# A change to a kernel

A Trainium2 kernel in raw Bass. Each change is traced through the code before it is run; then its result is given, and at the end why.

## The inputs

From the reference program:

~~~python
D_MODEL = 1024
BATCH = 1
SEQ = 256
DEPTH = 1
CTX_LEN = 256
GRID_W = 64
EPS = 1e-6
HG_HEADS = 4
HG_DK = 128
HG_DV = 128
HG_KDIM = HG_HEADS * HG_DK
HG_WIDTH = HG_HEADS * HG_DV
CHUNK = 32
HY_WIDTH = 512
HY_SHORT = 3
HY_EMB = 33
HY_FILTER_HIDDEN = 64
HY_FILTER_SCALE = 0.05
HY_DECAY_TARGET = 1e-2
HY_FAST_PCT = 0.3
HY_SLOW_PCT = 1.5
SPLIT_POINTS = (HG_KDIM, 2 * HG_KDIM, 3 * HG_KDIM, 3 * HG_KDIM + HG_WIDTH,
                3 * HG_KDIM + 2 * HG_WIDTH, 3 * HG_KDIM + 2 * HG_WIDTH + 3 * HY_WIDTH)
IN_WIDTH = 3 * HG_KDIM + 2 * HG_WIDTH + 3 * HY_WIDTH + 2 * D_MODEL
N_GROUPS = 4
EXPERTS_PER_GROUP = 8
TOP_K = 2
D_EXPERT = 512
F32 = jnp.float32
DEPTH_2 = 2
N_EVEN = (DEPTH_2 + 1) // 2
N_ODD = DEPTH_2 // 2
M_HEADS = 4
M_HEAD_DIM = D_MODEL // M_HEADS
M_WIDTH = M_HEADS * M_HEAD_DIM
M_CHUNK = 128
M_CONV = 3
P_WINDOWS = (2, 4, 8, 16)
P_GROUPS = len(P_WINDOWS)
P_GROUP_DIM = D_MODEL // P_GROUPS
P_WIDTH = P_GROUPS * P_GROUP_DIM
N_GATE = 4 * M_HEADS
def setup_inputs(seed=0):
    out = dict(first_inputs(seed))
    for name, value in second_inputs(seed + 1).items():
        if name != "x":
            out[name + "_2"] = value
    return out
def setup_inputs(seed=0):
    import zlib
    import numpy as np
    out = dict(_drawn_inputs(seed))
    spreads = {}
    factors = {'ctx': 7.865,
     'c_ctx': 8.0,
     'ada_b': 2.954,
     'norm1_g': 3.154,
     'hgrn_lb': 4.976,
     'hgrn_norm_g': 6.464,
     'hy_conv_b': 8.0,
     'hy_filt_b1': 3.851,
     'hy_filt_freq1': 5.291,
     'hy_filt_freq2': 6.272,
     'moe_router_g_b': 8.0,
     'moe_router_e_b': 4.723,
     'b_mod_2': 2.702,
     'g_pre_2': 3.625,
     'g_post_2': 6.809,
     'ab_mnorm_2': 8.0,
     'ab_pool_scale_2': 8.0,
     'c_sink_2': 64.0}
    for name, (base, spread) in spreads.items():
        noise = np.random.default_rng([zlib.crc32(name.encode()), seed]).standard_normal(out[name].shape)
        drawn = base * np.exp(spread * noise) if base else spread * noise
        out[name] = __import__('jax').numpy.asarray(drawn.astype(out[name].dtype))
    for name, factor in factors.items():
        out[name] = (out[name] * factor).astype(out[name].dtype)
    return out
~~~

## The kernel

This version passes the check below. Parts that the changes do not touch are left out, as marked.

~~~python
import functools
from contextlib import ExitStack
import numpy as np
import concourse.bass as bass
from concourse import mybir
F32 = mybir.dt.float32
I32 = mybir.dt.int32
ALU = mybir.AluOpType
ACT = mybir.ActivationFunctionType
AXX = mybir.AxisListType.X
P = 128
D = 1024
DT = D // P
T = 256
# ... lines 15 to 32 left out
_COLS = [("ada_b", 48), ("n1g", 8), ("n2g", 8), ("fng", 8), ("lb", 16), ("hng", 1), ("cw", 36), ("cb", 12),
         ("hyd", 4), ("bm2", 48), ("gpre", 16), ("gpost", 16), ("acv", 48), ("mng", 8), ("psc", 8), ("gb", 1), ("lane", 1)]
# ... lines 35 to 113 left out
def layout(inputs):
# ... lines 115 to 125 left out
    vectors = {"ada_b": i["ada_b"], "n1g": i["norm1_g"], "n2g": i["norm2_g"], "fng": i["final_norm_g"], "lb": i["hgrn_lb"],
               "hng": i["hgrn_norm_g"], "cw": i["hy_conv_w"], "cb": i["hy_conv_b"], "hyd": i["hy_d"], "bm2": i["b_mod_2"],
               "gpre": i["g_pre_2"], "gpost": i["g_post_2"], "acv": i["ab_conv_2"], "mng": i["ab_mnorm_2"],
               "psc": i["ab_pool_scale_2"], "gb": gb, "lane": np.tile(np.arange(NX, dtype=np.float32), P // NX)}
    a = shape_constants()
    a["vecs"] = np.concatenate([cols(vectors[n]) for n, _ in _COLS], 1)
# ... lines 132 to 159 left out
class Arena:
    def __init__(self, tensor, words):
        self.tensor, self.words, self.at = tensor, words, 0
    def mark(self):
        return self.at
    def to(self, mark):
        self.at = mark
# ... lines 167 to 179 left out
def build(nc, d, out):
    ctx = ExitStack()
    with ctx:
# ... lines 183 to 193 left out
        mod2 = sb("mod2", [P, 48, 2])
# ... lines 195 to 197 left out
        H = sb("H", [P, DT, T2])
# ... lines 199 to 207 left out
        WORK = 33300
        work = sb("work", [P, WORK])
        f_slot = [work[:, WORK - (3 + i) * SLOT // 2:WORK - (2 + i) * SLOT // 2] for i in range(4)]
        ar = Arena(work, WORK)
        bank = [ctx.enter_context(nc.psum_tensor(f"bank{i}", [P, 512], F32)) for i in range(8)]
        def vec(name, a=0, b=None):
            at, w = COL[name]
            return vecs[:, at + a:at + (w if b is None else b)]
        N_EARLY = 4
        early_slot = [work[:, WORK - (i + 1) * SLOT:WORK - i * SLOT] for i in range(N_EARLY)]
# ... lines 218 to 221 left out
        sq_ready, sumsq_done, std_done, rinv_done, rstd_mm = sem("sq_ready"), sem("sumsq_done"), sem("std_done"), sem("rinv_done"), sem("rstd_mm")
        scaled, hmod = sem("scaled"), sem("hmod")
# ... lines 224 to 242 left out
        def plan(src, steps=1, held=1):
            s = min(range(RING), key=lambda s: slot_until[s][0])
            slot_turns[s] += 1
            chunks.append((src, s, slot_turns[s], slot_until[s][1]))
# ... lines 247 to 249 left out
        def plan_early(src, i):
            slot_turns[RING + i] += 1
            chunks.append((src, RING + i, slot_turns[RING + i], early_last[i]))
# ... lines 253 to 286 left out
        for src in second:
            plan(src)
# ... lines 289 to 296 left out
        def chunk_wait(pe, c):
            _, s, turns, _ = chunks[c]
            pe.wait_ge(slot_filled[s], 16 * turns)
        def slot_k(c, k, a, b):
            return slot_ap(chunks[c][1])[:, k * 512 + a:k * 512 + b]
        def slot_w(c, k, a, b):
            return slot_ap(chunks[c][1])[:, k * 1024 + a:k * 1024 + b]
        def load_chunk(sp, c):
            src, s, _, displaced = chunks[c]
            if displaced is not None:
# ... lines 307 to 320 stand in the diff
                if k == DT - 1:
                    mm.then_inc(sumsq_done, 1)
        def norm_spread_pe(pe, n):
            u = norm_use["pe"]
            norm_use["pe"] += 1
            q = n // 4
            pe.wait_ge(rinv_done, u + 1)
            for j in range(4):
                mm = nc.tensor.matmul(bank[NORM_BANK[u]][:, j * q:(j + 1) * q], bc(ident[:, 32 * j:32 * j + 1], [P, P]), rstd[:, u % 2, 0:q],
                                      start=True, stop=True, skip_group_check=True)
            mm.then_inc(rstd_mm, 1)
        def norm_pe(pe, src, n):
            norm_sum_pe(pe, src, n, range(DT))
            norm_spread_pe(pe, n)
        def squares_act(act, src, sq, s):
            for k in range(DT):
                nc.scalar.activation(sq[:, k, s], src[:, k, s], ACT.Square).then_inc(sq_ready, 1)
        def std_act(act, n):
# ... lines 339 to 341 left out
            nc.scalar.activation(rstd[:, u % 2, 0:n // 4], bank[NORM_BANK[u]][:, 0:n // 4], ACT.Sqrt, bias=epsc[:], scale=1.0 / D).then_inc(std_done, 1)
# ... lines 343 to 346 left out
        def norm_rows_dve(dve):
# ... lines 348 to 350 left out
            return bank[NORM_BANK[u]]
        mod_use = {"act": 0, "dve": 0}
        def coef_dve(chain, g, mod, at_scale, halves):
            for j in halves:
                chain.link(nc.vector.tensor_scalar(coef[:, j, :], mod[:, at_scale:at_scale + DT, j], 1.0, None, ALU.add))
                chain.link(nc.vector.tensor_tensor(coef[:, j, :], coef[:, j, :], g, ALU.mult))
        def modulate_dve(dve, halves):
            rows = norm_rows_dve(dve)
            for k in range(DT):
                for j in halves:
# ... lines 361 to 363 left out
                    nc.vector.scalar_tensor_tensor(out=H[:, k, s], in0=X[:, k, s], scalar=coef[:, j, k:k + 1],
                                                   in1=rows[:, at], op0=ALU.mult, op1=ALU.mult).then_inc(scaled, 1)
        def modulate_act(act, mod, at_shift, halves):
            for k in range(DT):
                for j in halves:
# ... lines 369 to 371 left out
                    nc.scalar.activation(H[:, k, s], H[:, k, s], ACT.Identity,
                                         bias=mod[:, at_shift + k, j:j + 1]).then_inc(hmod, 1)
        m0 = ar.mark()
# ... lines 375 to 379 left out
        m_first = ar.mark()
# ... lines 381 to 401 left out
        def loads_act(act):
            act.dma_start(cvec[:], d["cvec"]).then_inc(cvec_in, 16)
            for dst, src in ((zfeat[0:33, :], d["zfeat"]), (fw1[0:33, :], d["hy_filt_w1"]), (fcol[0:64, :], d["fcol"]),
                             (fw2[0:64, :], d["hy_filt_w2"]), (fw3[0:64, :], d["hy_filt_w3"])):
                act.dma_start(dst, src).then_inc(filt_in, 16)
# ... lines 407 to 430 left out
        def mod_step_dve(dve, m):
# ... lines 432 to 436 left out
            mod, b, at = (mod1, "ada_b", 4 * m) if m < 12 else (mod2, "bm2", 4 * (m - 12))
            nc.vector.tensor_tensor(mod[:, at:at + 4, :], bank[4][:, 0:P].rearrange("p (g r) -> p g r", r=32)[:, :, 0:2],
                                    bc(vec(b, at, at + 4).unsqueeze(2), [P, 4, 2]), ALU.add).then_inc(mcol_out, 1)
        def mod_pe(pe):
# ... lines 441 to 466 left out
            norm_sum_pe(pe, H, T2, range(DT))
# ... lines 468 to 472 left out
        def mod_act(act, chain):
# ... lines 474 to 483 left out
            squares_act(act, X, H, slice(0, T2))
# ... lines 485 to 490 left out
            for dst, src in SMALL:
                act.dma_start(dst, src).then_inc(small_in, 16)
# ... lines 493 to 497 left out
        def mod_dve(dve, chain):
# ... lines 499 to 523 left out
            lbv = vec("lb").rearrange("p (l n) -> p l n", l=2)
# ... lines 525 to 536 left out
            coef_dve(chain, vec("n1g"), mod1, 8, (0, 1))
# ... lines 538 to 549 left out
        m_gla = ar.mark()
# ... lines 551 to 565 left out
        def proj_first(pe, c, rhs, n, modulated, extra=None):
# ... lines 567 to 570 left out
            for k in range(DT):
                pe.wait_ge(hmod, modulated(k))
# ... lines 573 to 579 left out
        def proj_rows(pe, c, t, last, mid):
# ... lines 581 to 584 left out
            for k in range(DT):
                mm = nc.tensor.matmul(bank[i % NB][:], H[:, k, t * P:(t + 1) * P], slot_k(c, k, 0, 512), start=(k == 0), stop=(k == DT - 1))
# ... lines 587 to 596 left out
        def h_all(k):
            return H[:, k, :]
        def h_x(k):
            return H[:, k, 0:T]
# ... lines 601 to 645 left out
        m_ya = ar.mark()
# ... lines 647 to 735 left out
        def gla_act(act, chain):
# ... lines 737 to 743 left out
            def raw(n):
                b = next_tile(act)
                nc.scalar.copy(H[:, n, T:T2], b[:, 0:T]).then_inc(proj_out, 1)
# ... lines 747 to 782 left out
        def gla_dve(dve, chain):
# ... lines 784 to 849 left out
            for b in range(2):
# ... lines 851 to 854 left out
                chain.link(nc.vector.scalar_tensor_tensor(out=y, in0=bank[6 + b][:], scalar=vec("hng"), in1=r, op0=ALU.mult, op1=ALU.mult))
# ... lines 856 to 893 left out
        def hy_act(act, chain):
# ... lines 895 to 898 left out
            for n in range(8):
                nc.scalar.copy(hyp[:, n, 1:T + 1], H[:, n, T:T2]).then_inc(hy_raw, 1)
# ... lines 901 to 908 left out
        def hy_dve(dve, chain):
            nc.vector.memset(hyp, 0.0).then_inc(conv_done, 1)
            for n in range(12):
# ... lines 912 to 916 left out
                chain.link(nc.vector.tensor_scalar(u, hyp[:, n, 0:T], vec("cw", n, n + 1), vec("cb", n, n + 1), ALU.mult, ALU.add))
                chain.link(nc.vector.scalar_tensor_tensor(out=u, in0=hyp[:, n, 1:T + 1], scalar=vec("cw", 12 + n, 13 + n), in1=u, op0=ALU.mult, op1=ALU.add))
                chain.link(nc.vector.scalar_tensor_tensor(out=u, in0=hyp[:, n, 2:T + 2], scalar=vec("cw", 24 + n, 25 + n), in1=u, op0=ALU.mult, op1=ALU.add))
# ... lines 920 to 931 left out
            for j in range(4):
                dve.wait_ge(y_mm, j + 1)
                y = bank[4 + j][:, 0:T]
                chain.link(nc.vector.scalar_tensor_tensor(out=ybT[:, j, :], in0=hyu[:, j, :], scalar=vec("hyd", j, j + 1), in1=y, op0=ALU.mult, op1=ALU.add))
# ... lines 936 to 945 left out
        def merge_pe(pe):
            for c in (10, 11):
# ... lines 948 to 950 left out
                if c == 10:
                    norm_sum_pe(pe, H, T, range(DT), T)
# ... lines 953 to 979 left out
            norm_pe(pe, H, T)
        def merge_act(act, chain):
            act.dma_start(m_mask, d["m_mask"]).then_inc(mmask_in, 16)
            act.wait_ge(ctx2_in, 16)
            squares_act(act, X, H, slice(T, T2))
# ... lines 985 to 987 left out
            modulate_act(act, mod2, 0, (1,))
            for k in range(DT):
                act.wait_ge(x1_done, k + 1)
                nc.scalar.activation(H[:, k, 0:T], X[:, k, 0:T], ACT.Square).then_inc(sq_ready, 1)
            std_act(act, T)
        def merge_dve(dve, chain):
            coef_dve(chain, vec("gpre", 0, 8), mod2, 8, (1,))
# ... lines 995 to 1011 left out
        turns = {"pe_a": 0, "act_a": 0, "dve_a": 0, "pe_d": 0, "dve_d": 0, "raw_act": 0, "raw_dve": 0}
# ... lines 1013 to 1049 left out
        def weave(a, b, na, nb):
            live = [(a, na), (b, nb)]
            while live:
                for g, n in tuple(live):
                    for _ in range(n):
                        if next(g, "end") == "end":
# ... lines 1056 to 1058 left out
        def norm_sum_turn(pe, s):
            u = norm_use["pe"]
            b = a_turn(pe)
            for k in range(DT):
                pe.wait_ge(sq_ready, DT * (u - (u > WEIGHTED)) + k + 1)
                for j in range(4):
                    at = s.start + j * 64
                    mm = nc.tensor.matmul(b[32 * j:32 * j + 32, 0:64], ones[:, 0:32], H[:, k, at:at + 64], start=(k == 0), stop=(k == DT - 1), skip_group_check=True)
            mm.then_inc(a_mm, 1)
        def norm_spread_turn(pe):
            u = norm_use["pe"]
            norm_use["pe"] += 1
            pe.wait_ge(rinv_done, u + 1)
            b = d_turn(pe)
            for j in range(4):
                mm = nc.tensor.matmul(b[:, j * 64:(j + 1) * 64], bc(ident[:, 32 * j:32 * j + 1], [P, P]), rstd[:, u % 2, 0:64], start=True, stop=True, skip_group_check=True)
            mm.then_inc(d_mm, 1)
        def norm_std_turn(act):
            u = norm_use["act"]
            norm_use["act"] += 1
            b = a_take(act)
            nc.scalar.activation(rstd[:, u % 2, 0:64], b[:, 0:64], ACT.Sqrt, bias=epsc[:], scale=1.0 / D).then_inc(a_out, 1)
# ... lines 1081 to 1085 left out
        (g_neg, g_exp, w_arg, w_exp, mmask_in, raw_done, xa_done, xe_done, s_done, t2_done, cst_done, hn_done, o_mul, o_sq, o_std, z_mul,
         pads_ready, pm_done, yp_done, ym_done, x_new, pool_in) = (
            sem(n) for n in ("g_neg", "g_exp", "w_arg", "w_exp", "mmask_in", "raw_done", "xa_done", "xe_done", "s_done", "t2_done", "cst_done",
                             "hn_done", "o_mul", "o_sq", "o_std", "z_mul", "pads_ready", "pm_done", "yp_done", "ym_done", "x_new", "pool_in"))
# ... lines 1090 to 1092 left out
        Q, K, V, O, Z, PU, PG, OUT = (0, 1), (2, 3), (4, 5), (6, 7), (8, 9), (10, 11), (12, 13), (14, 15, 16, 17)
# ... lines 1094 to 1096 left out
        m_cst = ar.mark()
        def flat_tiles(ap, n, t):
            return ap.rearrange("p n t -> p (n t)")[:, 0:n * t].rearrange("p (n t) -> p n t", t=t)
        class Mixer:
            def __init__(self, hf, wide):
                self.hf, self.s, self.j = hf, (slice(T, T2) if hf == 0 else slice(0, T)), 1 - hf
                self.ym = ar.take(DT, T) if wide else H[:, :, 0:T]
                m = ar.mark()
                self.xe = ar.take(2, T)
                pairs = 2 if wide else 1
                self.qk = [ar.take(8, T) for _ in range(pairs)] * (2 // pairs)
                self.m_kv, self.m_kv_end = ar.mark() - 8 * T, ar.mark()
                self.va = [ar.take(TT, 2, MD + 1) for _ in range(pairs)] * (2 // pairs)
# ... lines 1110 to 1115 stand in the diff
                self.negM, self.gmask = ar.take(T), self.t1[:, 0, 0:T]
                self.ss, self.dn = ar.take(4), ar.take(2, 1)
                flat = self.kw.rearrange("p d t n -> p (d t n)")
                self.so, self.sz = flat[:, 0:512], flat[:, 512:1024]
                top = ar.mark()
# ... lines 1121 to 1126 left out
                if wide:
                    self.pool_w, self.pool_inv = ar.take(2 * NPOOL, MD), ar.take(NPOOL, T)
                    sil = ar.take(2, 512)
                    self.yo = self.qk[0]
                else:
                    assert ar.mark() <= end_raw
                    ar.to(top)
                    sil = self.pm.rearrange("p a b t -> p a (b t)")
                    self.yo = flat_tiles(self.pp, DT, T)
                self.sil = [sil[:, i, :] for i in range(2)]
                early = self.ym if wide else work[:, m_hn:m_hn + DT * T].rearrange("p (n t) -> p n t", t=T)
# ... lines 1138 to 1160 left out
        def f_src(i):
            n = next((n for n in F_AT if F_AT[n] in (i, i - 1)), None)
# ... lines 1163 to 1168 left out
        def f_load(act, i):
            to, src = f_src(i)
            act.dma_start(to, src).then_inc(f_in[i % NF], 16)
# ... lines 1172 to 1179 left out
            return slot_k(X_AT[n], k, a, b)
        def w_q(m, n, k, a, b):
            if m.hf == 0:
                return f_slot[(F_AT[n] + k // 8) % NF][:, (k % 8) * 256 + a:(k % 8) * 256 + b]
            return ring[:, chunks[X_AT[n]][1], k * 256 + a:k * 256 + b]
        def gates_pe(pe, m):
            b = a_turn(pe)
            for k in range(DT):
                pe.wait_ge(hmod, (2 + 3 * m.hf) * DT + k + 1)
                mm = nc.tensor.matmul(b[:, 0:T], gate_w[:, k, :], H[:, k, m.s], start=(k == 0), stop=(k == DT - 1))
            mm.then_inc(a_mm, 1)
        def tiles_pe(pe, m, n, split=True):
            w_wait(pe, m, n)
            for pair in range(2):
                b = a_turn(pe)
                for j in range(2):
                    at = (2 * pair + j) * P
                    for k in range(DT):
                        mm = nc.tensor.matmul(b[:, j * T:(j + 1) * T], w_k(m, n, k, at, at + P), H[:, k, m.s], start=(k == 0), stop=(k == DT - 1), skip_group_check=True)
                    if j == 0 and split:
                        yield
                mm.then_inc(a_mm, 1)
                if pair == 1:
                    w_done(m, n)
                yield
        def rows_pe(pe, m, n):
            w_wait(pe, m, n)
            for t in range(TT):
                b = a_turn(pe)
                at = m.s.start + t * P
                for k in range(DT):
                    mm = nc.tensor.matmul(b[:], H[:, k, at:at + P], w_k(m, n, k, 0, 512), start=(k == 0), stop=(k == DT - 1))
                    if k == 3:
                        yield
                mm.then_inc(a_mm, 1)
                if t == 1:
                    w_done(m, n)
                yield
        def gate_cols_pe(pe, m):
            pe.wait_ge(w_exp, m.hf + 1)
            b = d_turn(pe)
            for q, src in enumerate((m.gt[3], m.gt[5], m.gt[6], m.gt[7])):
                for c in range(TT):
                    mm = nc.tensor.transpose(b[:, (2 * q + c) * 64:(2 * q + c + 1) * 64], src[0:64, c * P:(c + 1) * P], ident[0:64, 0:64])
# ... lines 1224 to 1316 left out
        def norm_steps_pe(pe, m):
            norm_sum_turn(pe, m.s)
            yield
            norm_spread_turn(pe)
            yield
        def tiles_act(act, m, n, take, split=True):
            for pair in range(2):
                if split:
                    yield
                b = a_take(act)
                if pair == 1:
                    f_next(act, m, F_AT[n])
                take(act, m, b, pair)
                yield
        def raw_act(act, m, b, pair):
            i = turns["raw_act"]
            turns["raw_act"] += 1
# ... lines 1334 to 1337 left out
        def va_act(act, m, hp):
            for t in range(TT):
                yield
                b = a_take(act)
                if t == 1:
                    f_next(act, m, F_AT[V[hp]])
                if hp == 1:
                    act.wait_ge(hn_done, m.t2_no(1, 1, 1))
                nc.scalar.copy(m.va[hp][:, t, :, 0:MD], b[:].rearrange("p (h e) -> p h e", h=2)).then_inc(a_out, 1)
                yield
        def gate_in_act(act, m):
            b = a_take(act)
            nc.scalar.activation(m.gt[0], b[:, 0:T], ACT.Identity, bias=vec("gb")).then_inc(a_out, 1)
# ... lines 1351 to 1429 left out
        def pu_act(act, m, c, split=True):
            yield from tiles_act(act, m, PU[c], lambda act, m, b, pair: pp_act(act, m, b, 2 * c + pair), split)
        def pg_act(act, m, c, split=True):
            yield from tiles_act(act, m, PG[c], lambda act, m, b, pair: sil_act(act, m, b, 2 * c + pair), split)
        def out_act(act, m):
            for r in range(4):
# ... lines 1436 to 1442 left out
                halves = b[:].rearrange("p (j t) -> p j t", j=2)
                nc.scalar.activation(H[:, 2 * r:2 * r + 2, m.s], halves, ACT.Square).then_inc(sq_ready, 2)
                nc.scalar.copy(m.yo[:, 2 * r:2 * r + 2, :], halves).then_inc(a_out, 1)
                yield
        def post_act(act, m):
# ... lines 1448 to 1457 stand in the diff
                mod_use["act"] += 1
                act.wait_ge(scaled, mod_use["act"])
                nc.scalar.activation(H[:, k, m.s], H[:, k, m.s], ACT.Identity, bias=mod[:, at_shift + k, m.j:m.j + 1]).then_inc(hmod, 1)
            yield
        def conv_dve(dve, chain, m, c):
# ... lines 1463 to 1466 left out
            for j in range(2):
                n = 8 * part + 4 * hp + 2 * pair + j
                u, r = m.qk[hp][:, 4 * part + 2 * pair + j, :], m.raw[:, i % 2, j, :]
                chain.link(nc.vector.tensor_scalar(u, r[:, 0:T], vec("acv", n, n + 1), None, ALU.mult))
                chain.link(nc.vector.scalar_tensor_tensor(out=u, in0=r[:, 1:T + 1], scalar=vec("acv", 16 + n, 17 + n), in1=u, op0=ALU.mult, op1=ALU.add))
                ins = nc.vector.scalar_tensor_tensor(out=u, in0=r[:, 2:T + 2], scalar=vec("acv", 32 + n, 33 + n), in1=u, op0=ALU.mult, op1=ALU.add)
# ... lines 1473 to 1610 left out
        def heads_dve(dve, m, hp):
            for hl in range(2):
                b = d_take(dve)
                for j in range(2):
                    n = 4 * hp + 2 * hl + j
                    nc.vector.tensor_scalar(m.ym[:, n, :], b[:, j * T:(j + 1) * T], vec("mng", n, n + 1), None, ALU.mult).then_inc(ym_done, 1)
# ... lines 1617 to 1647 left out
        def pool_late_dve(dve, chain, m):
            no = turns["dve_a"]
            a_seen(NPOOL)
            for _ in range(8):
# ... lines 1652 to 1660 left out
        def mixed_group_dve(dve, m, g):
            b = d_take(dve)
            for j in range(2):
                n = 2 * g + j
                ins = nc.vector.tensor_scalar(m.yp[:, n, :], b[:, j * T:(j + 1) * T], vec("psc", n, n + 1), None, ALU.mult)
# ... lines 1666 to 1687 left out
        def post_dve2(dve, chain, m):
            L, V = chain.link, nc.vector
            norm_inv_turn(dve)
            L(V.tensor_tensor(gcoef[:, m.j, :], vec("gpost", 0, 8), mod2[:, 16:24, m.j], ALU.mult))
            yield
            rows = d_take(dve)
            scaled_to = {}
            for k in range(DT + 1):
                if k < DT:
                    V.scalar_tensor_tensor(out=m.yo[:, k, :], in0=m.yo[:, k, :], scalar=gcoef[:, m.j, k:k + 1], in1=rows[:, 0:T],
                                           op0=ALU.mult, op1=ALU.mult).then_inc(chain.s, 1)
                    chain.n += 1
                    scaled_to[k] = chain.n
                if k >= 1:
                    dve.wait_ge(chain.s, scaled_to[k - 1])
                    V.tensor_tensor(X[:, k - 1, m.s], X[:, k - 1, m.s], m.yo[:, k - 1, :], ALU.add).then_inc(x_new, 1)
            V.sem_inc(d_out, 1)
            yield
        def next_dve(dve, chain, m, g, mod, at_scale):
            coef_dve(chain, g, mod, at_scale, (m.j,))
            norm_inv_turn(dve)
            yield
            rows = d_take(dve)
            for k in range(DT):
                mod_use["dve"] += 1
                nc.vector.scalar_tensor_tensor(out=H[:, k, m.s], in0=X[:, k, m.s], scalar=coef[:, m.j, k:k + 1], in1=rows[:, 0:T],
                                               op0=ALU.mult, op1=ALU.mult).then_inc(scaled, 1)
            dve.wait_ge(scaled, mod_use["dve"])
            nc.vector.sem_inc(d_out, 1)
            yield
        ar.to(m_cst)
        mprev, mlast, mdec = ar.take(4), ar.take(4), ar.take(4)
        m_cst = ar.mark()
# ... lines 1721 to 1732 left out
        m_moe = ar.mark()
        tri = ar.take(P)
        member = ar.take(TT, NX)
        count = ar.take(1)
# ... lines 1737 to 1739 left out
        el, eq8, key8, oh1, oh2, tm8 = (ar.take(TT, 8) for _ in range(6))
# ... lines 1741 to 1748 left out
        def router_pe(pe):
            head = head_pe(pe)
            for k in range(DT):
                pe.wait_ge(hmod, 3 * DT + k + 1)
            for t in range(TT):
                for k in range(DT):
                    mm = nc.tensor.matmul(bank[0][:, 64 * t:64 * t + 36], H[:, k, t * P:(t + 1) * P], router_w[:, k, :], start=(k == 0), stop=(k == DT - 1))
                mm.then_inc(rt_mm, 1)
            for t in range(TT):
                for k in range(DT):
                    if t and k % 4 == 0:
                        pe.wait_ge(hrow_out, k // 4 + 1)
                    mm = nc.tensor.transpose(bank[2 + k // 4][:, (k % 4) * P:(k % 4 + 1) * P], H[:, k, t * P:(t + 1) * P], ident[:])
                    if k % 4 == 3:
                        mm.then_inc(hrow_mm, 1)
            next(head)
# ... lines 1765 to 1775 left out
            nc.tensor.matmul(bank[3][:, 0:NX], bc(vec("lane")[0:NX, :], [NX, P]), ranked[0:NX, :], start=True, stop=True, skip_group_check=True)
            nc.tensor.matmul(bank[3][:, NX:2 * NX], bc(key_col[0:NX, :], [NX, P]), ranked[0:NX, :],
                             start=True, stop=True, skip_group_check=True).then_inc(lane_mm, 1)
            next(head)
# ... lines 1780 to 1783 left out
            next(head)
# ... lines 1785 to 1791 left out
            for _ in head:
                pass
        def router_act(act, chain):
# ... lines 1795 to 1807 left out
            for _ in head:
                pass
        def router_dve(dve, chain):
            L = chain.link
            V = nc.vector
            coef_dve(chain, vec("n2g"), mod1, 32, (0,))
            modulate_dve(dve, (0,))
            ones_dve(mixers[0]).then_inc(pads_ready, 1)
            ck = vec("acv").rearrange("p (w n) -> p w n", w=3)[:, :, 8:16]
# ... lines 1817 to 1892 left out
        py = acc
        m_experts = ar.mark()
        extra = work[:, WORK - 2 * HALF:WORK].rearrange("p (s w) -> p s w", w=HALF)
# ... lines 1896 to 1899 left out
        for p, (_, experts) in enumerate(PASSES):
# ... lines 1901 to 1927 left out
        step_of = [n for n in range(6 * NPASS) for _ in range(PASSES[n // 6][1])]
        FILL_FOUR, FILL_TWO = (2, 2, 2, 2, 2, 2, 2, 1, 1), (0, 0, 0, 1, 0, 1, 0, 0, 0)
        def fill(body, p, i):
            for _ in range((FILL_FOUR if PASSES[p][1] == 4 else FILL_TWO)[i]):
                next(body, None)
        def start(body):
            for _ in range(4):
                next(body, None)
        def finish(body):
            for _ in body:
                pass
# ... lines 1939 to 1952 left out
        def moe_pe(pe):
# ... lines 1954 to 1957 left out
            after = counts()
# ... lines 1959 to 1963 left out
            assert counts() == after
        def moe_act(act, chain):
# ... lines 1966 to 1969 left out
            after, n_after = counts(), chain.n
# ... lines 1971 to 1975 left out
            assert counts() == after and chain.n == n_after
        def moe_dve(dve, chain):
# ... lines 1978 to 1981 left out
            after, n_after = counts(), chain.n
# ... lines 1983 to 1987 left out
            assert counts() == after and chain.n == n_after
# ... lines 1989 to 2015 left out
        def sparse_pe(pe, body):
# ... lines 2017 to 2026 left out
            def project(p, b, n, at):
                experts = PASSES[p][1]
                w = P // experts
                for half in range(2):
# ... lines 2031 to 2037 left out
                    if at + half < 3:
                        fill(body, p, at + half)
            def down(p, n):
                experts = PASSES[p][1]
                w = P // experts
                for half in range(2):
# ... lines 2044 to 2052 left out
                    fill(body, p, 5 + half)
            gather(0)
            start(body)
            for p in range(NPASS):
# ... lines 2057 to 2061 left out
                fill(body, p, 3)
# ... lines 2063 to 2066 left out
                fill(body, p, 4)
# ... lines 2068 to 2071 left out
                fill(body, p, 7)
                fill(body, p, 8)
            finish(body)
        def sparse_act(act, body):
# ... lines 2076 to 2079 left out
            start(body)
            for p in range(NPASS):
                fill(body, p, 0)
# ... lines 2083 to 2086 left out
                fill(body, p, 1)
                fill(body, p, 2)
# ... lines 2089 to 2091 left out
                fill(body, p, 3)
                act.wait_ge(phid_mm, p + 1)
                nc.scalar.copy(phid_t.rearrange("p f s -> p (f s)"), bank[0][:]).then_inc(phid_t_out, 1)
                fill(body, p, 4)
                fill(body, p, 5)
# ... lines 2097 to 2100 left out
                fill(body, p, 6)
                act.wait_ge(py_out, 2 * p + 2)
                act.dma_start(expert_rows[p * P:(p + 1) * P, :], py[:, p % 2, :]).then_inc(rows_stored[p % 2], 16)
                for i in (7, 8):
                    fill(body, p, i)
            finish(body)
# ... lines 2107 to 2109 left out
        def sparse_dve(dve, body, chain):
# ... lines 2111 to 2124 left out
            start(body)
            for p in range(NPASS):
                for i in (0, 1, 2):
                    fill(body, p, i)
# ... lines 2129 to 2135 left out
                fill(body, p, 3)
# ... lines 2137 to 2140 left out
                fill(body, p, 4)
                fill(body, p, 5)
# ... lines 2143 to 2148 left out
                fill(body, p, 6)
                for i in (7, 8):
                    fill(body, p, i)
            finish(body)
# ... lines 2153 to 2155 left out
        ar.to(m_moe)
        hid = ar.take(2, 4, T)
        sig = ar.take(2, 2, 512)
        ar.to(m_experts)
        mixers = [Mixer(0, False)]
# ... lines 2161 to 2166 stand in the diff
            yield from tiles_pe(pe, mixers[0], Q[0])
        def head_act(act):
            gate_in_act(act, mixers[0])
            for pair in range(2):
                b = a_take(act)
                if pair == 1:
                    f_next(act, mixers[0], F_AT[Q[0]])
                raw_act(act, mixers[0], b, pair)
                yield
        def body_pe(pe):
            m = mixers[0]
            yield from tiles_pe(pe, m, K[0])
            yield from rows_pe(pe, m, V[0])
            yield from gate_cols_pe(pe, m)
            for hp in range(2):
                if hp:
                    yield from tiles_pe(pe, m, Q[1])
                    yield from tiles_pe(pe, m, K[1])
                    yield from rows_pe(pe, m, V[1])
                yield from mlstm_pe(pe, m, 2 * hp)
                yield from mlstm_pe(pe, m, 2 * hp + 1)
                yield from rows_pe(pe, m, O[hp])
                yield from rows_pe(pe, m, Z[hp])
                yield from heads_pe(pe, m, hp)
            for c in range(2):
                yield from tiles_pe(pe, m, PU[c])
            yield
            yield from pool_pe(pe, m)
# ... lines 2195 to 2202 stand in the diff
            yield from tiles_act(act, m, K[0], raw_act)
            yield from va_act(act, m, 0)
            yield from gate_cols_act(act, m)
            for hp in range(2):
                if hp:
                    yield from tiles_act(act, m, Q[1], raw_act)
                    yield from tiles_act(act, m, K[1], raw_act)
                    yield from va_act(act, m, 1)
# ... lines 2211 to 2214 left out
                yield
            for c in range(2):
                yield from pu_act(act, m, c)
            for g in range(NPOOL + 1):
                yield
# ... lines 2220 to 2227 stand in the diff
        def body_dve(dve, chain):
            m = mixers[0]
            gates_in_dve(dve, chain, m)
            conv_dve(dve, chain, m, 0)
            yield
# ... lines 2233 to 2247 left out
            for hp in range(2):
                if hp:
# ... lines 2250 to 2254 left out
                    for _ in range(4):
# ... lines 2256 to 2258 left out
                yield from o_dve(dve, m, hp)
                yield from z_dve(dve, chain, m, hp)
                yield from heads_dve(dve, m, hp)
            pads_dve(m).then_inc(pads_ready, 1)
            yield from pool_late_dve(dve, chain, m)
# ... lines 2264 to 2271 stand in the diff
        def dense_sync(sp):
            def put(j, src):
                sp.dma_start(ring[:, moe_slots[j % RING], :], src).then_inc(dense_filled[j % RING], 16)
            put(0, expert_src(wg, 0))
            put(1, expert_src(wu, 0))
# ... lines 2277 to 2292 left out
        def dense_pe(pe):
            def filled(j, n):
                pe.wait_ge(dense_filled[j % RING], n)
            def narrow(slot, b0, signal):
                for f in range(4):
                    for k in range(DT):
                        mm = nc.tensor.matmul(bank[b0 + f // 2][:, (f % 2) * T:(f % 2) * T + T], ring[:, slot, k * 512 + f * P:k * 512 + (f + 1) * P],
                                              H[:, k, 0:T], start=(k == 0), stop=(k == DT - 1), skip_group_check=True)
# ... lines 2301 to 2384 left out
        rn_x, rn_h = rstd[:, (WEIGHTED - 1) % 2, 0:Q_TOK], rstd[:, WEIGHTED % 2, 0:Q_TOK]
        def last1_pe(pe):
            for j in range(DT):
                if j >= 4:
                    pe.wait_ge(accT_out, x_at[j - 4])
# ... lines 2390 to 2396 stand in the diff
                    mm = nc.tensor.matmul(bank[NORM_BANK[WEIGHTED]][32 * j:32 * j + 32, 0:Q_TOK], ones[:, 0:32], weighted_sq[:, k, j * Q_TOK:(j + 1) * Q_TOK],
                                          start=(k == 0), stop=(k == DT - 1), skip_group_check=True)
            mm.then_inc(sumsq_done, 1)
            norm_use["pe"] += 2
            pe.wait_ge(rinv_done, WEIGHTED + 1)
# ... lines 2402 to 2406 left out
        def last1_act(act):
            for k in range(DT):
                act.wait_ge(accT_out, x_at[k])
                nc.scalar.activation(H[:, k, 0:T], X[:, k, 0:T], ACT.Square).then_inc(sq_ready, 1)
# ... lines 2411 to 2414 left out
            for k in range(DT):
                mod_use["act"] += 1
                act.wait_ge(scaled, mod_use["act"])
                nc.scalar.activation(H[:, k, 0:T], H[:, k, 0:T], ACT.Identity, bias=mod2[:, k, 0:1]).then_inc(hmod, 1)
        def last1_dve(dve, chain):
# ... lines 2420 to 2424 left out
            coef_dve(chain, vec("gpre", 0, 8), mod2, 8, (0,))
            L(V.tensor_tensor(coef[:, 0, :], coef[:, 0, :], vec("fng"), ALU.mult))
            L(V.tensor_tensor(gcoef[:, 0, :], vec("fng"), vec("fng"), ALU.mult))
# ... lines 2428 to 2436 left out
            dve.wait_ge(rinv_done, WEIGHTED)
            dve.wait_ge(sumsq_done, STD_BEFORE[WEIGHTED])
            L(V.tensor_tensor(rn_h, bank[NORM_BANK[WEIGHTED]][:, 0:Q_TOK], rn_x, ALU.mult))
            V.tensor_tensor(rn_h, rn_h, rn_x, ALU.mult).then_inc(std2_in, 1)
            dve.wait_ge(std_done, STD_BEFORE[WEIGHTED])
# ... lines 2442 to 2444 left out
            dve.wait_ge(rstd_mm, STD_BEFORE[WEIGHTED] - 1)
            for k in range(DT):
                mod_use["dve"] += 1
                V.scalar_tensor_tensor(out=H[:, k, 0:T], in0=X[:, k, 0:T], scalar=coef[:, 0, k:k + 1], in1=H_ROWS[:, 0:T],
                                       op0=ALU.mult, op1=ALU.mult).then_inc(scaled, 1)
            dve.wait_ge(rstd_mm, STD_BEFORE[WEIGHTED])
            dve.wait_ge(scaled, mod_use["dve"])
            for k in range(DT):
                ins = V.scalar_tensor_tensor(out=X[:, k, 0:T], in0=X[:, k, 0:T], scalar=vec("fng", k, k + 1), in1=X_ROWS[:, 0:T],
# ... lines 2454 to 2456 left out
        yo = ar.take(DT, T)
# ... lines 2458 to 2463 left out
        m_att_end = mixers[1].m_kv
        assert ar.mark() <= m_att_end
        ar.to(m_att_end)
        ak = ar.take(2, T2)
        av = ar.take(4, AKV * AD)
        assert ar.mark() <= mixers[1].m_kv_end
# ... lines 2470 to 2475 stand in the diff
                    mm = nc.tensor.matmul(b[:, j * T:(j + 1) * T], slot_k(AT_C, k, j * P, (j + 1) * P), H[:, k, T:T2], start=(j + k == 0), stop=(k == DT - 1), skip_group_check=True)
                if j == 0:
                    yield
            mm.then_inc(a_mm, 1)
            yield
            b = a_turn(pe)
            for t in range(TT):
                for k in range(DT):
                    mm = nc.tensor.matmul(b[:, t * 256:(t + 1) * 256], H[:, k, T + t * P:T + (t + 1) * P], slot_k(AT_C, k, 256, 512), start=(t + k == 0), stop=(k == DT - 1), skip_group_check=True)
                if t == 0:
                    yield
            mm.then_inc(a_mm, 1)
            yield
        def keys_ctx_act(act):
            b = a_take(act)
            nc.scalar.copy(ak[:, :, T:T2], b[:].rearrange("p (n t) -> p n t", n=2)).then_inc(a_out, 1)
# ... lines 2492 to 2497 stand in the diff
        def mix_pe(pe):
            m = mixers[1]
# ... lines 2500 to 2508 stand in the diff
            finish(rows_pe(pe, m, Z[0]))
            finish(pool_pe(pe, m))
            finish(heads_pe(pe, m, 0))
            finish(tiles_pe(pe, m, Q[1]))
            finish(tiles_pe(pe, m, K[1]))
            finish(rows_pe(pe, m, V[1]))
            finish(weave(both(mlstm_pe(pe, m, 2), mlstm_pe(pe, m, 3)), both(tiles_pe(pe, m, PG[0], False), tiles_pe(pe, m, PG[1], False)), 3, 1))
            finish(rows_pe(pe, m, O[1]))
            finish(rows_pe(pe, m, Z[1]))
            out = out_pe(pe, m)
            next(out)
            next(out)
# ... lines 2521 to 2523 left out
            for _ in range(2):
                for _ in norm_steps_pe(pe, m):
                    next(kv)
        def mix_act(act, chain):
            m = mixers[1]
            wide_from.update(act_a=turns["act_a"])
            act.dma_start(m.pool_w, d["ab_pool_w_2"].rearrange("g (k p) n -> p (g k) n", p=P)).then_inc(pool_in, 16)
            act.dma_start(m.pool_inv, d["pool_inv"]).then_inc(pool_in, 16)
# ... lines 2532 to 2540 stand in the diff
            finish(z_act(act, m, 0))
            finish(tiles_act(act, m, Q[1], raw_act))
            finish(tiles_act(act, m, K[1], raw_act))
            finish(va_act(act, m, 1))
            finish(weave(both(mlstm_act(act, m, 2), mlstm_act(act, m, 3)), both(pg_act(act, m, 0, False), pg_act(act, m, 1, False)), 3, 1))
            finish(o_act(act, m, 1))
            finish(z_act(act, m, 1))
# ... lines 2548 to 2554 stand in the diff
            wide_from.update(dve_d=turns["dve_d"])
# ... lines 2556 to 2569 stand in the diff
            finish(o_dve(dve, m, 0))
            finish(z_dve(dve, chain, m, 0))
            finish(mixed_dve(dve, m))
            finish(heads_dve(dve, m, 0))
            for c in range(4):
                conv_dve(dve, chain, m, 4 + c)
# ... lines 2576 to 2581 left out
            finish(post_dve2(dve, chain, m))
            a_seen()
            finish(next_dve(dve, chain, m, vec("gpre", 8, 16), mod2, 32))
            a_seen()
        def post_dve(dve, chain, layer, both, at_out):
            L, V = chain.link, nc.vector
            n = T2 if both else T
            for j in range(1 + both):
                L(V.tensor_tensor(gcoef[:, j, :], vec("gpost", 8 * layer, 8 * layer + 8), mod2[:, 24 * layer + 16:24 * layer + 24, j], ALU.mult))
# ... lines 2591 to 2594 left out
            for k in range(DT + 1):
                if k < DT:
                    for j in range(1 + both):
                        s = slice(j * T, (j + 1) * T)
                        V.scalar_tensor_tensor(out=yo[:, k, s], in0=yo[:, k, s], scalar=gcoef[:, j, k:k + 1], in1=rows[:, s],
# ... lines 2600 to 2602 left out
                if k >= 1:
                    dve.wait_ge(chain.s, scaled_to[k - 1])
                    V.tensor_tensor(X[:, k - 1, 0:n], X[:, k - 1, 0:n], yo[:, k - 1, 0:n], ALU.add).then_inc(x_new, 1)
        rope_in, swap_mm, rope_done, amask_in = sem("rope_in"), sem("swap_mm"), sem("rope_done"), sem("amask_in")
        P13 = 48
        def in3_pe(pe):
            turned = [0]
            def turn(upto):
                while turned[0] < upto:
                    n = turned[0]
                    turned[0] += 1
                    src = ak[:, n, 0:T] if n < 2 else aq[:, n - 2, :]
# ... lines 2615 to 2619 left out
                    nc.tensor.matmul(bank[4 + n % 2][:, 0:T], swap, src, start=True, stop=True).then_inc(swap_mm, 1)
# ... lines 2621 to 2624 left out
            for k in range(DT):
                pe.wait_ge(hmod, 6 * DT + k + 1)
                for j in range(2):
                    mm = nc.tensor.matmul(bank[(i + j) % NB][:, 0:T], slot_k(c, k, j * P, (j + 1) * P), H[:, k, 0:T], start=(k == 0), stop=(k == DT - 1))
                    if k == DT - 1:
                        mm.then_inc(proj_mm, 1)
                for t in range(TT):
                    mm = nc.tensor.matmul(bank[(i + 2 + t) % NB][:, 0:256], H[:, k, t * P:(t + 1) * P], slot_k(c, k, 256, 512), start=(k == 0), stop=(k == DT - 1))
# ... lines 2633 to 2686 left out
        def att_pe(pe):
            for w in range(NW + 3):
                if w < NW:
                    i, t, m, _ = duo(w)
# ... lines 2691 to 2709 left out
                if w >= 3:
                    v = w - 3
                    i, t, m, _ = duo(v)
# ... lines 2713 to 2761 left out
        def out3_pe(pe):
            for n in range(2):
                c = AT_CO + n
                chunk_wait(pe, c)
                for j in range(4):
                    proj_tile(pe, c, j, lambda k: az[:, k, :], T, j == 3)
                    if 4 * n + j >= 2:
                        norm_sum_pe(pe, H, T, (4 * n + j - 2,))
            norm_sum_pe(pe, H, T, (DT - 2, DT - 1))
            norm_spread_pe(pe, T)
        def out3_act(act, chain):
            for n in range(DT):
                b = next_tile(act)
                nc.scalar.activation(H[:, n, 0:T], b[:, 0:T], ACT.Square).then_inc(sq_ready, 1)
                nc.scalar.copy(yo[:, n, 0:T], b[:, 0:T]).then_inc(proj_out, 1)
# ... lines 2777 to 2785 left out
        def _(act):
            chain = Chain(act, act_step)
            loads_act(act)
            for n, (_, f, _) in enumerate(RUN):
# ... lines 2790 to 2793 left out
        def _(dve):
            chain = Chain(dve, dve_step)
            for n, (_, _, f) in enumerate(RUN):
# ... lines 2797 to 2800 left out
        def _(pe):
            for n, (f, _, _) in enumerate(RUN):
# ... lines 2803 to 2806 left out
        def _(pool):
            rows_pool(pool)
        @block.sync
        def _(sp):
# ... lines 2811 to 2818 left out
            for k in range(DT):
                sp.wait_ge(x_new, 2 * DT + k + 1)
# ... lines 2821 to 2834 left out
~~~

## The check

Each version is built for the chip and then run in the instruction-level simulator with its race detector on. The run must end, and the outputs must be finite and agree with the reference within bounds. A version can fail by a data race, a semaphore race, a deadlock, NaN or inf, wrong values, a read of memory that it has not written, or a refusal by the build. The simulator fills memory that was never written with NaN and refuses most reads of bytes that still belong to an earlier tile. The race detector takes semaphore waits and drains, with what follows from them, as order. Queue order serves between TensorE's matmuls and transposes, except in the row-tile case below; on another engine it does not order a compute instruction's write after an earlier compute instruction's read, whatever the distance. It also counts as data races, when nothing orders them, two engines on one PSUM bank and 32-partition quadrant, reads included; two matmuls from different row tiles of one tiling mode into one bank and quadrant; and two Pool instructions in which different Q7 cores both read or both write the same 16 partitions, the cores being counted from each operand's start partition. A wait on an engine's compute instruction covers its earlier compute instructions. Most reads of SBUF or PSUM bytes last written under another tensor's name are refused, padding included.

## Change 1, to the kernel above

~~~diff
--- before.py
+++ after.py
@@ -307,14 +307,14 @@
                 sp.wait_ge(*last_use[displaced])
             sp.dma_start(slot_ap(s), src).then_inc(slot_filled[s], 16)
         norm_use = {"pe": 0, "act": 0, "dve": 0}
-        NORM_BANK = (7, 6, 1, None, None, 4, 5, None, None, 7)
-        WEIGHTED = 6
+        NORM_BANK = (7, 6, 1, 4, 5, None, None, None, None, 7)
+        WEIGHTED = 4
         STD_BEFORE = [sum(b is not None for b in NORM_BANK[:u + 1]) for u in range(len(NORM_BANK))]
-        def norm_sum_pe(pe, src, n, ks, lo=0):
+        def norm_sum_pe(pe, src, n, ks, lo=0, ahead=0):
             u = norm_use["pe"]
             q = n // 4
             for k in ks:
-                pe.wait_ge(sq_ready, DT * (u - (u > WEIGHTED)) + k + 1)
+                pe.wait_ge(sq_ready, DT * (u - (u > WEIGHTED)) + ahead + k + 1)
                 for j in range(4):
                     mm = nc.tensor.matmul(bank[NORM_BANK[u]][32 * j:32 * j + 32, 0:q], ones[:, 0:32], src[:, k, lo + j * q:lo + (j + 1) * q],
                                           start=(k == 0), stop=(k == DT - 1), skip_group_check=True)
@@ -1110,6 +1110,7 @@
                 m_hn = ar.mark()
                 self.hn = [ar.take(TT, 2 * MD) for _ in range(pairs)] * (2 // pairs)
                 self.kw = ar.take(2, TT, MD)
+                self.m_kw_end = ar.mark()
                 self.t1, self.t2 = ar.take(2, MD + 1), ar.take(2, MD + 1)
                 self.raw = ar.take(2, 2, T + 2)
                 end_raw = ar.mark()
@@ -1448,10 +1449,11 @@
             norm_std_turn(act)
             yield
             yield
-        def next_act(act, m, ready, count, mod, at_shift):
+        def next_squares_act(act, m, ready, count):
             for k in range(DT):
                 act.wait_ge(ready, count + k + 1)
                 nc.scalar.activation(H[:, k, m.s], X[:, k, m.s], ACT.Square).then_inc(sq_ready, 1)
+        def next_act(act, m, mod, at_shift):
             norm_std_turn(act)
             yield
             for k in range(DT):
@@ -2161,6 +2163,7 @@
         assert ar.at <= WORK - (2 + NF) * HALF, ar.at - WORK + (2 + NF) * HALF
         ar.to(m_cst)
         mixers.append(Mixer(1, True))
+        mixers[0].yo = work[:, mixers[1].m_kw_end - DT * T:mixers[1].m_kw_end].rearrange("p (n t) -> p n t", t=T)
         def head_pe(pe):
             gates_pe(pe, mixers[0])
             yield
@@ -2195,8 +2198,6 @@
             for c in range(2):
                 yield from tiles_pe(pe, m, PG[c])
             yield from out_pe(pe, m)
-            yield from norm_steps_pe(pe, m)
-            yield from norm_steps_pe(pe, m)
         def body_act(act, chain):
             m = mixers[0]
             gate_exp_act(act, chain, m)
@@ -2220,8 +2221,6 @@
             for c in range(2):
                 yield from pg_act(act, m, c)
             yield from out_act(act, m)
-            yield from post_act(act, m)
-            yield from next_act(act, m, x_new, 0, mod2, 24)
         def gates_in_dve(dve, chain, m):
             dve.wait_ge(a_out, a_seen())
             nc.vector.scalar_tensor_tensor(out=m.gt[1], in0=m.gt[0], scalar=-1.0, in1=m.gt[0], op0=ALU.mult, op1=ALU.min).then_inc(g_neg, 1)
@@ -2264,8 +2263,6 @@
             for c in range(2):
                 yield from pg_dve(dve, m, c)
             yield from out_dve(dve, m)
-            yield from post_dve2(dve, chain, m)
-            yield from next_dve(dve, chain, m, vec("gpre", 8, 16), mod2, 32)
         dense_filled = [sem(f"dense_filled{i}") for i in range(RING)]
         acc_out = sem("acc_out")
         acc_clear = sem("acc_clear")
@@ -2390,7 +2387,7 @@
                 for t in range(TT):
                     mm = nc.tensor.transpose(bank[j % 4][:, t * P:(t + 1) * P], acc[:, t, j * P:(j + 1) * P], ident[:])
                 mm.then_inc(accT_mm, 1)
-            norm_sum_pe(pe, H, T, range(DT))
+            norm_sum_pe(pe, H, T, range(DT), ahead=DT)
             for k in range(DT):
                 pe.wait_ge(accT_out, weighted_at[k])
                 for j in range(4):
@@ -2470,6 +2467,7 @@
         m_att_end = ar.mark()
         def kv_ctx_pe(pe):
             chunk_wait(pe, AT_C)
+            pe.wait_ge(hmod, 6 * DT)
             b = a_turn(pe)
             for j in range(2):
                 for k in range(DT):
@@ -2492,6 +2490,9 @@
         def values_ctx_act(act):
             b = a_take(act)
             nc.scalar.copy(av[:, 2:4, :], b[:].rearrange("p (t n) -> p t n", t=TT)).then_inc(a_out, 1)
+        def step_on(body, n):
+            for _ in range(n):
+                next(body, None)
         def both(a, b):
             yield from a
             yield from b
@@ -2500,9 +2501,16 @@
             wide_from.update(pe_a=turns["pe_a"], pe_d=turns["pe_d"])
             last1_pe(pe)
             gates_pe(pe, m)
-            finish(tiles_pe(pe, m, Q[0]))
+            queries, values, context = tiles_pe(pe, m, Q[0]), rows_pe(pe, m, V[0]), mixers[0]
+            step_on(queries, 2)
+            norm_sum_turn(pe, context.s)
+            finish(queries)
+            norm_spread_turn(pe)
             finish(tiles_pe(pe, m, K[0]))
-            finish(rows_pe(pe, m, V[0]))
+            norm_sum_turn(pe, context.s)
+            step_on(values, 2)
+            norm_spread_turn(pe)
+            finish(values)
             finish(gate_cols_pe(pe, m))
             finish(weave(both(mlstm_pe(pe, m, 0), mlstm_pe(pe, m, 1)), both(tiles_pe(pe, m, PU[0], False), tiles_pe(pe, m, PU[1], False)), 3, 1))
             finish(rows_pe(pe, m, O[0]))
@@ -2532,9 +2540,17 @@
             last1_act(act)
             gate_in_act(act, m)
             gate_exp_act(act, chain, m)
-            finish(tiles_act(act, m, Q[0], raw_act))
+            queries, values, context = tiles_act(act, m, Q[0], raw_act), va_act(act, m, 0), mixers[0]
+            after = next_act(act, context, mod2, 24)
+            step_on(queries, 2)
+            norm_std_turn(act)
+            finish(queries)
+            next_squares_act(act, context, x_new, 0)
             finish(tiles_act(act, m, K[0], raw_act))
-            finish(va_act(act, m, 0))
+            step_on(after, 1)
+            step_on(values, 2)
+            finish(after)
+            finish(values)
             finish(gate_cols_act(act, m))
             finish(weave(both(mlstm_act(act, m, 0), mlstm_act(act, m, 1)), both(pu_act(act, m, 0, False), pu_act(act, m, 1, False)), 3, 1))
             finish(o_act(act, m, 0))
@@ -2548,7 +2564,8 @@
             finish(out_act(act, m))
             finish(post_act(act, m))
             keys_ctx_act(act)
-            finish(next_act(act, m, x_new, DT, mod2, 24))
+            next_squares_act(act, m, x_new, DT)
+            finish(next_act(act, m, mod2, 24))
             values_ctx_act(act)
         def mix_dve(dve, chain):
             m = mixers[1]
@@ -2556,14 +2573,19 @@
             last1_dve(dve, chain)
             ones_dve(m)
             pads_dve(m).then_inc(pads_ready, 1)
+            post = post_dve2(dve, chain, mixers[0])
+            after = next_dve(dve, chain, mixers[0], vec("gpre", 8, 16), mod2, 32)
             gates_in_dve(dve, chain, m)
             conv_dve(dve, chain, m, 0)
+            step_on(post, 1)
             gate_scan_dve(dve, chain, m)
             conv_dve(dve, chain, m, 1)
+            finish(post)
             gate_max_dve(dve, chain, m)
             conv_dve(dve, chain, m, 2)
             gate_arg_dve(dve, chain, m)
             conv_dve(dve, chain, m, 3)
+            finish(after)
             a_seen(2)
             finish(gate_cols_dve(dve, chain, m))
             finish(weave(both(mlstm_dve(dve, chain, m, 0), mlstm_dve(dve, chain, m, 1)), both(pool_dve(dve, chain, m, 0), pool_dve(dve, chain, m, 1)), 3, 1))
~~~

### Trace

1. The hunks, in order.
 - NORM_BANK/WEIGHTED: last1's two norms become uses 3 and 4 (banks 4, 5). Context's two become uses 5 and 6 (turn banks). `norm_sum_pe` gains `ahead`.
 - Mixer: records `m_kw_end`.
 - `next_act`: its squares are split out as `next_squares_act`.
 - `mixers[0].yo`: moved to the 2048 words ending at mixers[1]'s `m_kw_end`.
 - body_pe, body_act, body_dve: lose context's post and next steps (`rstd`, X, H[:, :, T:T2], `sq_ready`, `x_new`, `scaled`, `hmod`).
 - last1_pe: passes `ahead=DT`.
 - kv_ctx_pe: adds a wait `hmod` >= 6*DT.
 - `step_on`: new helper.
 - mix_pe, mix_act, mix_dve: receive context's steps, woven between Q[0], K[0], V[0] and the conv calls.

2. `sq_ready`. Uses 0 to 2 take 24 counts. Body's `out_act` still gives `.then_inc(sq_ready, 2)` four times, making 32. last1_act then gives 33..40. last1's first use is u=3, with wait 8*3 + 8 + k + 1 = 33..40, so `ahead` is needed and correct. The weighted use (u=4) waits on `accT_out` only. Context's first norm is u=5: 8*(5-1)+k+1 = 33..40, already met, and its squares (25..32) are earlier on the same queue. Context's second is u=6: 41..48, supplied by `next_squares_act`. Mixer 1 has u=7 and 8: 49..64. The last is u=9: 65..72. All agree.

3. `rstd` halves. WEIGHTED=4 gives `rn_x` half 1 and `rn_h` half 0, the same parities as with 6. Context's uses 5 and 6 take halves 1 and 0. STD_BEFORE is computed from the tuple: at index 4 it is 5, as it was at old index 6, because the two None entries before it contributed nothing. last1's `std_done` and `rstd_mm` waits keep their values.

4. `x_new`. `post_dve2` for context gives 1..8, and `next_squares_act(act, context, x_new, 0)` waits for 1..8. Mixer 1 gives 9..16, and its call uses DT. The sync engine's `2 * DT + k + 1` is unchanged. Agreement.

5. `scaled`. Both the DVE and the activation sides count with `mod_use`, in queue order. Both now do last1 before context, so the numbers pair up. No fault there.

6. `hmod`, counted by its producers. The first modulation covers two halves (16), and merge's `modulate_act(act, mod2, 0, (1,))` brings it to 24. That fits `gates_pe` for hf 0, which waits (2+0)*8+k+1 = 17..24. The router waits `3 * DT + k + 1` = 25..32, so the total after it is 32. Before the change, context's `next_act` in the body gave 33..40, last1_act gave 41..48, and mixer 1's `next_act` gave 49..56; in3's `6 * DT + k + 1` = 49..56 fits. Some early producers are in left-out lines, but the printed consumers fix these totals.

7. The same count after the change. The body no longer calls `next_act`, so last1_act's eight increments, `.then_inc(hmod, 1)`, are 33..40. Context's eight come from `finish(after)` in mix_act and are 41..48. Mixer 1's remain 49..56. The new kv_ctx_pe wait, `6 * DT` = 48, matches context being finished, and in3 is unaffected.

8. Does any consumer sit between last1 and context's modulation? mix_pe runs `last1_pe(pe)` and then `gates_pe(pe, m)` with m = mixers[1], hf = 1. The unchanged line is `pe.wait_ge(hmod, (2 + 3 * m.hf) * DT + k + 1)`. At k=0 it asks for 41, at k=3 for 44, at k=7 for 48. At that point `hmod` can reach only 40.

9. Can the missing increment arrive while PE waits? Increment 41 comes from the modulation loop of `next_act(act, context, ...)`.
 - Activation: mix_act first runs `gate_in_act(act, m)`, whose `a_take` needs the turn that `gates_pe` signals with `mm.then_inc(a_mm, 1)`. That matmul is behind the stuck wait, and the `after` loop is later on the same in-order queue.
 - VectorE: `next_dve` would need `norm_inv_turn` and a `d_take` for the second norm. PE issues that in `norm_spread_turn`, after `gates_pe`. `gates_in_dve` also waits on `a_out`, which comes from `gate_in_act`.
 - No other printed line increments `hmod` here, and last1_act produces exactly eight.
 The cycle is therefore closed: PE waits for 41, activation for `a_mm`, VectorE for `a_out`. The Trainium skill's page on debugging hangs names an unsatisfiable set of semaphore waits as a usual cause of a kernel hang, and this is such a set.

10. The new `yo` address. DT*T = 2048 words. Mixer 1's `kw` is 2*2*256 = 1024 words and each `hn` entry is 2*512 = 1024, so the range is hn[1] plus kw of mixer 1. Body's `out_act` writes it while the expert stage is live. Whether the range meets an expert buffer depends on arena offsets in left-out lines, so no overlap can be shown. Within the mix phase, `finish(post)` precedes the mLSTM steps on VectorE.

11. The remaining mix interleaving, by turns. PE takes Q pair 0 (two `next` calls), the context sum, Q pair 1, the spread, K, the sum, V row 0, the spread, V row 1. mix_act takes Q pair 0, `norm_std_turn`, Q pair 1, K, the second standard deviation through `step_on(after, 1)`, V row 0, the modulation, V row 1. The a-turn order matches: Q, norm, Q, K, K, norm, V, V. The matching order does not help, because none of these is reached.

12. Weighing. The sum-of-squares, `rstd`, `x_new` and `scaled` numbers were carried over consistently. The `hmod` threshold in `gates_pe` was not: it still assumes context's eight increments come before last1's. The stall holds on every schedule, while an overlap at the new `yo` is only possible. The forecast is that the run stops at mixer 1's gate matmul with PE, activation and VectorE waiting on each other.

Verdict before the run: it deadlocks (chance of passing: 4 in 100).

### Result

The version deadlocked.

~~~text
DeadlockException: Deadlock detected!
simulate(): machine quiescent with 53 timeline(s) still parked — deadlock:
  core 0 I-10404: parked on SemWait { wait: SyncWait { sync_type: semaphore, id: 116, ant_name: Some("hmod"), wait_mode: sem_ge_imm, wait_value: Some(41), wait_reg: None }, receive_overhead_ns: 29 }
  core 0 I-1091: parked on SemWait { wait: SyncWait { sync_type: semaphore, id: 177, ant_name: Some("a_mm"), wait_mode: sem_ge_imm, wait_value: Some(46), wait_reg: None }, receive_overhead_ns: 8 }
[cut]
~~~

## Trying a fix

Steps 8 and 9 found this fault. The message parks I-10404 on `hmod` >= 41, the k = 0 wait of `gates_pe` for mixers[1], and I-1091 on `a_mm` >= 46, the signal behind it. The factor 3 must become 2; the rest is cut.

~~~diff
--- before.py
+++ after.py
@@ -1187,5 +1187,5 @@
             b = a_turn(pe)
             for k in range(DT):
-                pe.wait_ge(hmod, (2 + 3 * m.hf) * DT + k + 1)
+                pe.wait_ge(hmod, (2 + 2 * m.hf) * DT + k + 1)
                 mm = nc.tensor.matmul(b[:, 0:T], gate_w[:, k, :], H[:, k, m.s], start=(k == 0), stop=(k == DT - 1))
             mm.then_inc(a_mm, 1)
~~~

For hf 1 the wait becomes 33..40, exactly the increments of `last1_act`; hf 0 keeps 17..24. The context reads in `kv_ctx_pe` stay guarded by 48, and `in3_pe` by 49..56. The turn orders match on the printed queues. The remaining risk is a fault hidden behind the stall: the moved `mixers[0].yo` may meet an expert buffer or `weighted_sq`, whose places are left out. Passing is still the likelier end. Chance of passing: 84 in 100.

The patched version passed the check.

The run confirms that the waits of `gates_pe` can be met and that the moved `yo` raised no fault in the simulator; the patched version was not run on a chip. It does not prove the `yo` move or the new `hmod` wait in `kv_ctx_pe` by themselves, since no run tested those hunks alone. The patch cures the fault and gives up no part of the change; the printed code shows no other place to mend.

## Why change 1 failed

The rule comes from the code: a counting semaphore's threshold must cover every increment that the guarded read depends on, and must be reachable from increments that do not themselves depend on the wait. After the change, the counts 41..48 came only from context's modulation, which depended on the waiting gate matmul. Before the change the body had run context's `next_act` before `last1_act`, so the factor 3 in `gates_pe` was right for hf = 1: it skipped context's eight counts and covered the writes of `H[:, k, 0:T]` that the matmul reads.

A chip would hang too: the debugging page of the Trainium skill names unsatisfiable semaphore waits as a cause of hangs.

The trace in hindsight. The forecast was right, and steps 7 to 9 decided it; they hold. Step 6 leaned on left-out producers for the early counts; the stall, and the pass of the patched version, fit them. The overlap at the new `yo` in step 10 stayed open before the run; the patched version keeps that address and passed.

To carry over. When a block that increments a counting semaphore moves behind another producer, recompute every consumer's threshold, including those in unchanged lines, and check which producer's counts each now covers.
